# A change to a kernel

A Trainium2 kernel in Tile. Each change is traced through the code before it is run; then its result is given, and at the end why.

## The inputs

From the reference program:

~~~python
D_MODEL = 1024
BATCH = 1
SEQ = 256
DEPTH = 2
N_MIXERS = 2
N_CONV_LAYERS = (DEPTH + 1) // 2
N_ATTN_LAYERS = DEPTH // 2
N_HEADS = 16
HEAD_DIM = D_MODEL // N_HEADS
MOBA_BLOCK = 256
MOBA_TOP_K = 3
Q_CHUNK = 64
CONV_WIDTH = 31
D_FF = 4 * D_MODEL
N_MOD = 6
EPS = 1e-6
kernel_name = "hybrid_conv_moba_adaln_trunk"
_drawn_inputs = setup_inputs
def setup_inputs(seed: int = 0) -> dict:
    key = jax.random.key(seed)
    ks = iter(jax.random.split(key, 32))
    nrm = lambda shape, s: jax.random.normal(next(ks), shape, jnp.float32) * s
    D = D_MODEL
    return {
        "x": nrm((BATCH, SEQ, D), 1.0),
        "c": nrm((BATCH, D), 1.0),
        "ada_w": nrm((DEPTH, D, N_MOD * D), 0.5 * D ** -0.5),
        "ada_b": nrm((DEPTH, N_MOD * D), 0.02),
        "mix_norm_g": 1.0 + nrm((DEPTH, D), 0.1),
        "mlp_norm_g": 1.0 + nrm((DEPTH, D), 0.1),
        "conv_w_in": nrm((N_CONV_LAYERS, D, 2 * D), D ** -0.5),
        "conv_b_in": nrm((N_CONV_LAYERS, 2 * D), 0.02),
        "conv_dw": nrm((N_CONV_LAYERS, CONV_WIDTH, D), CONV_WIDTH ** -0.5),
        "conv_dw_b": nrm((N_CONV_LAYERS, D), 0.02),
        "conv_ln_g": 1.0 + nrm((N_CONV_LAYERS, D), 0.1),
        "conv_ln_b": nrm((N_CONV_LAYERS, D), 0.02),
        "conv_w_out": nrm((N_CONV_LAYERS, D, D), D ** -0.5),
        "conv_b_out": nrm((N_CONV_LAYERS, D), 0.02),
        "attn_w_qkv": nrm((N_ATTN_LAYERS, D, 3 * D), D ** -0.5),
        "attn_q_norm_g": 1.0 + nrm((N_ATTN_LAYERS, HEAD_DIM), 0.1),
        "attn_k_norm_g": 1.0 + nrm((N_ATTN_LAYERS, HEAD_DIM), 0.1),
        "attn_w_o": nrm((N_ATTN_LAYERS, D, D), D ** -0.5),
        "mlp_w1": nrm((DEPTH, D, D_FF), D ** -0.5),
        "mlp_w2": nrm((DEPTH, D_FF, D), D_FF ** -0.5),
    }
def setup_inputs(seed=0):
    import zlib
    import numpy as np
    out = dict(_drawn_inputs(seed))
    spreads = {}
    factors = {'conv_b_in': 8.0,
     'conv_dw_b': 7.632,
     'conv_ln_b': 8.0,
     'conv_b_out': 8.0,
     'attn_q_norm_g': 8.0,
     'attn_k_norm_g': 6.435}
    for name, (base, spread) in spreads.items():
        noise = np.random.default_rng([zlib.crc32(name.encode()), seed]).standard_normal(out[name].shape)
        drawn = base * np.exp(spread * noise) if base else spread * noise
        out[name] = __import__('jax').numpy.asarray(drawn.astype(out[name].dtype))
    for name, factor in factors.items():
        out[name] = (out[name] * factor).astype(out[name].dtype)
    return out
~~~

## The kernel

This version passes the check below.

~~~python
from contextlib import ExitStack
import concourse.bass as bass
import concourse.tile as tile
from concourse import mybir
from concourse.masks import make_identity
from concourse._compat import with_exitstack
F32 = mybir.dt.float32
F32R = mybir.dt.float32r
I32 = mybir.dt.int32
AF = mybir.ActivationFunctionType
OP = mybir.AluOpType
AX = mybir.AxisListType
P = 128
S = 256
D = 1024
KT = D // P
FF = 4096
H = 16
DH = 64
TAPS = 31
EPS = 1e-6
NE = S + 2
PE_CONV = (2, 3, 4, 5, 6, 7)
DVE_CONV = (0, 1)
@with_exitstack
def trunk(ctx, tc, x, c, ada_w, ada_b, mix_g, mlp_g, w_in, b_in, dw, dw_b, ln_g, ln_b, w_out, b_out,
          w_qkv, qn_g, kn_g, w_o, w1, w2, out):
    nc = tc.nc
    sy, act, dve, pool, pe = nc.sync, nc.scalar, nc.vector, nc.gpsimd, nc.tensor
    ctx.enter_context(tc.manual_schedule(engines={mybir.EngineType.PE}))
    const = ctx.enter_context(tc.tile_pool(name="const", bufs=1))
    wp = ctx.enter_context(tc.tile_pool(name="wp", bufs=3))
    work = ctx.enter_context(tc.tile_pool(name="work", bufs=3))
    small = ctx.enter_context(tc.tile_pool(name="small", bufs=4))
    mmp = ctx.enter_context(tc.tile_pool(name="mmp", bufs=4, space=bass.MemoryType.PSUM))
    axp = ctx.enter_context(tc.tile_pool(name="axp", bufs=3, space=bass.MemoryType.PSUM))
    dram = ctx.enter_context(tc.tile_pool(name="dram", bufs=6, space=bass.MemoryType.DRAM))
    def aux(name):
        return axp.tile([P, 512], F32, name=name, tag="ax")
    def held(name):
        return axp.tile([P, 512], F32, name=name, tag="a1", bufs=1)
    def mm_bank(name):
        return mmp.tile([P, 512], F32, name=name, tag="mm")
    clock = [0]
    later = []
    behind = []
    def at(d, f):
        later.append((clock[0] + d, f))
    def tick():
        clock[0] += 1
        due = [x for x in later if x[0] <= clock[0]]
        later[:] = [x for x in later if x[0] > clock[0]]
        for _, f in sorted(due, key=lambda x: x[0]):
            f()
    def drain():
        while later:
            tick()
    def aside(n):
        for _ in range(min(n, len(behind))):
            behind.pop(0)()
    cctx = ExitStack()
    cp = cctx.enter_context(tc.tile_pool(name="conv", bufs=1))
    sp = cctx.enter_context(tc.tile_pool(name="start", bufs=1))
    kctx = ExitStack()
    kp_ = kctx.enter_context(tc.tile_pool(name="keep", bufs=4))
    ident = const.tile([P, P], F32, name="ident")
    make_identity(nc, ident)
    VEC, cols = {}, {}
    def v128(ap):
        return ap.rearrange("l (n p) -> (l n) p", p=P)
    def stage(name, parts, eng):
        rows = sp.tile([P, P], F32, name=name + "r")
        at_ = 0
        for nm, ap, n in parts:
            if ap.shape[-1] == P:
                eng.dma_start(rows[at_:at_ + n, :], ap)
            else:
                for h in range(2):
                    eng.dma_start(rows[at_:at_ + 1, h * DH:(h + 1) * DH], ap)
            VEC[nm] = (name, at_)
            at_ += n
        return rows[:at_]
    def stage_t(name, rows):
        n = rows.shape[0]
        ps = aux("vt")
        pe.transpose(ps[:, :n], rows, ident[:n, :n])
        cols[name] = const.tile([P, n], F32, name=name)
        dve.tensor_copy(cols[name], ps[:, :n])
    def warm_up(n):
        ps = aux("wu")
        for _ in range(n):
            pe.matmul(ps[:, :P], ident, ident, start=True, stop=True)
    def V(name, i=0, n=1):
        t, at_ = VEC[name]
        return cols[t][:, at_ + i:at_ + i + n]
    rows_a = stage("va", [("c", v128(c), 8)], sy)
    xt = sp.tile([P, 2 * 1152], F32, name="xt", tag="xt")[:, :2 * D].rearrange("p (t d) -> p t d", t=2)
    sc0 = wp.tile([P, 2048], F32, name="raw", bufs=5)
    sy.dma_start(sc0, ada_w[0, :, D:D + 256].rearrange("(k p) n -> p k n", p=P))
    for t in range(2):
        sy.dma_start(xt[:, t], x[0, t * P:(t + 1) * P, :])
    warm = small.tile([P, 1], F32, name="warm")
    dve.memset(warm, 0.0)
    act.activation(warm, warm, AF.Sigmoid)
    rows_b = stage("vb", [("mix", v128(mix_g), 16), ("adab", v128(ada_b), 96)], act)
    cond = const.tile([P, KT, 32], F32, name="cond")
    dve.memset(cond, 0.0)
    stage_t("va", rows_a)
    csig = small.tile([P, KT], F32, name="csig")
    act.activation(csig, V("c", 0, KT), AF.Sigmoid)
    dve.tensor_mul(cond[:, :, 0], V("c", 0, KT), csig)
    warm_up(8)
    stage_t("vb", rows_b)
    warm_up(0)
    ones2 = const.tile([P, P], F32, name="ones2")
    pool.memset(ones2, 1.0 / S)
    ones1 = const.tile([P, 1], F32, name="ones1")
    pool.memset(ones1, 1.0)
    onesD = const.tile([P, 1], F32, name="onesD")
    pool.memset(onesD, 1.0 / D)
    hsel = const.tile([P, 32], F32, name="hsel")
    pool.memset(hsel, 0.0)
    for h in range(2):
        pool.memset(hsel[h * DH:(h + 1) * DH, h:h + 1], 1.0 / DH)
    xT = const.tile([P, KT, S], F32, name="xT")
    xh = const.tile([P, KT, NE], F32R, name="xh")
    xl = const.tile([P, KT, NE], F32R, name="xl")
    pool.memset(xh[:, :, S:].bitcast(F32), 0.0)
    pool.memset(xl[:, :, S:].bitcast(F32), 0.0)
    rs_ext = const.tile([P, NE], F32, name="rs_ext")
    pool.memset(rs_ext, 1.0)
    mod = const.tile([P, 2, 6, KT], F32, name="mod")
    gm = const.tile([P, 2, 2, KT], F32, name="gm")
    ones32 = const.tile([P, 32], F32, name="ones32")
    pool.memset(ones32, 1.0)
    sel4 = const.tile([P, 4], F32, name="sel4")
    sel = const.tile([P, 32], F32, name="sel")
    pool.tensor_copy(sel4, ident[:, 0:P:32])
    def rsqrt(v, n):
        y = small.tile([P, 16], F32, name="rsq_y", tag="rsq_y")[:, :n]
        t = small.tile([P, 16], F32, name="rsq_t", tag="rsq_t")[:, :n]
        i = small.tile([P, 16], I32, name="rsq_i", tag="rsq_i")[:, :n]
        dve.tensor_scalar(i, v.bitcast(I32), 1, None, op0=OP.logical_shift_right)
        dve.tensor_scalar(y.bitcast(I32), i, -1.0, float(0x5F3759DF), op0=OP.mult, op1=OP.add)
        for _ in range(3):
            dve.tensor_mul(t, y, y)
            dve.scalar_tensor_tensor(t, t, -0.5, v, op0=OP.mult, op1=OP.mult)
            dve.scalar_tensor_tensor(y, t, 1.5, y, op0=OP.add, op1=OP.mult)
        return y
    def raw():
        return wp.tile([P, 2048], F32, name="raw", bufs=5)
    def load(src):
        r = raw()
        sy.dma_start(r, src)
        return r
    def split(r, pool_kt=3, parts=1):
        wh = wp.tile([P, 2048], F32R, name="wh")
        wl = wp.tile([P, 2048], F32R, name="wl")
        n = 2048 // parts
        for a in range(0, 2048, n):
            act.copy(wh[:, a:a + n], r[:, a:a + n])
            m = a + n - 256 * pool_kt
            if m > a:
                dve.tensor_sub(wl[:, a:m], r[:, a:m], wh[:, a:m].bitcast(F32))
            if pool_kt:
                pool.tensor_tensor(wl[:, m:a + n], r[:, m:a + n], wh[:, m:a + n].bitcast(F32), op=OP.subtract)
        return wh, wl
    def kmajor(src):
        return src.rearrange("(k p) n -> p k n", p=P)
    def mm3(ps, wh, wl, ah, al, start, stop, **kw):
        pe.matmul(ps, wh, ah, start=start, stop=False, **kw)
        pe.matmul(ps, wh, al, start=False, stop=False, **kw)
        pe.matmul(ps, wl, ah, start=False, stop=stop, **kw)
        tick()
    def ada_store(l, v, i0, n, ps):
        m = mod[:, l, v, i0:i0 + n]
        b = V("adab", 48 * l + 8 * v + i0, n)
        if len(ps.shape) == 3:
            dve.tensor_add(m.rearrange("p (a b) -> p a b", a=ps.shape[1]), ps,
                           b.rearrange("p (a b) -> p a b", a=ps.shape[1]))
        else:
            dve.tensor_add(m, ps, b)
        if v in (1, 4):
            g = V("mix" if v == 1 else "mlp", 8 * l + i0, n)
            dve.scalar_tensor_tensor(gm[:, l, v // 4, i0:i0 + n], m, 1.0, g, op0=OP.add, op1=OP.mult)
    def ada_q(l, v, q, r):
        r = r.rearrange("p (k n) -> p k n", k=KT)
        ps = aux("ada")
        for k in range(KT):
            g = k % 4
            pe.matmul(ps[32 * g:32 * g + 32, 0:256], cond[:, k, :], r[:, k, :], start=(k < 4), stop=(k >= 4),
                      tile_position=(0, 32 * g), skip_group_check=True)
        rs = work.tile([P, 256], F32, name="ada_s", bufs=2)
        act.copy(rs, ps[:, :256])
        def fin():
            pc = aux("adac")
            for i in range(2):
                pe.matmul(pc[:, i:i + 1], rs[:, i * P:(i + 1) * P], ones1, start=True, stop=True)
            ada_store(l, v, 2 * q, 2, pc[:, :2])
        return fin
    def gemv4(ps, vec32, r, first, last):
        for g in range(4):
            pe.matmul(ps[32 * g:32 * g + 32, 0:256], vec32, r[:, 256 * g:256 * g + 256], start=first, stop=last,
                      tile_position=(0, 32 * g), skip_group_check=True)
    def gemv4_copy(ps):
        rs = work.tile([P, 256], F32, name="ada_s", bufs=2)
        act.copy(rs, ps[:, :256])
        return rs
    def gemv4_cols(rs):
        pc = aux("adac")
        for i in range(2):
            pe.matmul(pc[:, 4 * i:4 * i + 4], rs[:, i * P:(i + 1) * P], sel4, start=True, stop=True)
        return pc[:, :8].rearrange("p (i g) -> p g i", i=2)
    def colsum(vec, put, d=14):
        ps = aux("cs")
        for g in range(4):
            pe.matmul(ps[32 * g:32 * g + 32, 0:256], ones32, vec[:, 256 * g:256 * g + 256], start=True, stop=True,
                      tile_position=(0, 32 * g), skip_group_check=True)
        rs = gemv4_copy(ps)
        at(d, lambda: put(gemv4_cols(rs)))
    ada_ps = {}
    def ada_load(l, v, kp):
        return load(kmajor(ada_w[l, 2 * kp * P:(2 * kp + 2) * P, v * D:(v + 1) * D]))
    def ada_pe(l, v, kp, r, bank=held):
        if kp == 0:
            ada_ps[l, v] = bank("ada")
        for j in range(2):
            gemv4(ada_ps[l, v], cond[:, 2 * kp + j, :], r[:, 1024 * j:1024 * j + 1024],
                  kp == 0 and j == 0, kp == 3 and j == 1)
        if kp == 3:
            rs = gemv4_copy(ada_ps[l, v])
            return lambda: ada_store(l, v, 0, KT, gemv4_cols(rs))
    def ada_dve(l, v, kp, d=32, r=None):
        r = ada_load(l, v, kp) if r is None else r
        if kp == 0:
            ada_ps[l, v] = work.tile([P, D], F32, name="ada_a", bufs=2)
        for c0 in (0, 512):
            a = ada_ps[l, v][:, c0:c0 + 512]
            for j in range(2):
                k = 2 * kp + j
                w = r[:, 1024 * j + c0:1024 * j + c0 + 512]
                if k == 0:
                    dve.tensor_scalar(a, w, cond[:, k, 0:1], None, op0=OP.mult)
                else:
                    dve.scalar_tensor_tensor(a, w, cond[:, k, 0:1], a, op0=OP.mult, op1=OP.add)
        def fin():
            colsum(ada_ps[l, v], lambda ps: ada_store(l, v, 0, KT, ps))
        if kp == 3:
            at(d, fin)
    xg = cp.tile([P, 2 * 1152], F32, name="xg")
    xnT = xg[:, :KT * S].rearrange("p (k s) -> p k s", k=KT)
    dq = cp.tile([P, KT, 32], F32, name="dq")
    dwT = cp.tile([P, len(DVE_CONV), TAPS], F32, name="dwT")
    def start_x():
        ins = {}
        for t in range(2):
            for i in range(0, KT, 4):
                ps = aux("xtp")
                for j in range(4):
                    pe.transpose(ps[:, j * P:(j + 1) * P], xt[:, t, (i + j) * P:(i + j + 1) * P], ident)
                ins[i] = (act.copy if i else dve.tensor_copy)(xT[:, i:i + 4, t * P:(t + 1) * P],
                                                              ps.rearrange("p (a b) -> p a b", a=4))
        return ins[0].ins, ins[4].ins
    def token_factors():
        ssq = small.tile([P, 2], F32, name="ssq0")
        for t in range(2):
            act.activation(xg[:, t * D:(t + 1) * D], xt[:, t], AF.Square, accum_out=ssq[:, t:t + 1])
        v0 = small.tile([P, 2], F32, name="v0")
        dve.tensor_scalar(v0, ssq, 1.0 / D, EPS, op0=OP.mult, op1=OP.add)
        r0 = rsqrt(v0, 2)
        def spread():
            ps = aux("r0b")
            for t in range(2):
                pe.transpose(ps[:, t * P:(t + 1) * P], r0[:, t:t + 1].to_broadcast([P, P]), ident)
            dve.tensor_copy(r0x, ps[:, :S])
            for i in range(KT):
                dve.tensor_mul(xnT[:, i, :], xT[:, i, :], r0x)
        at(36, spread)
    def conv_loads():
        Dr = sp.tile([P, D], F32, name="Dr")
        pool.memset(Dr, 0.0)
        for j in range(4):
            sy.dma_start(Dr[32 * j:32 * j + (8 if j < 3 else 7), :], dw[0, j::4, :])
        dwr = sp.tile([TAPS, len(DVE_CONV), P], F32, name="dwr")
        pool.dma_start(dwr, dw[0].rearrange("t (i p) -> t i p", p=P)[:, :len(DVE_CONV), :])
        return Dr, dwr
    def conv_consts(Dr, dwr):
        T = work.tile([P, D], F32, name="Tq", tag="ada_a", bufs=2)
        dve.transpose(T, Dr)
        dve.tensor_copy(dq.rearrange("p a (g q) -> p (a g) q", g=4), T.rearrange("p (n q) -> p n q", q=32)[:, :, :8])
        ps = aux("dwp")
        for i in DVE_CONV:
            pe.transpose(ps[:, TAPS * i:TAPS * (i + 1)], dwr[:, i, :], ident[:TAPS, :TAPS])
        n = len(DVE_CONV)
        dve.tensor_copy(dwT.rearrange("p a b -> p (a b)"), ps[:, :n * TAPS])
    UT, last_sg = {}, []
    def glu(i, psa, psg, ba, bg):
        sg = cp.tile([P, S], F32, name="sg", bufs=3)
        act.activation(sg, psg, AF.Sigmoid, bias=bg)
        last_sg[:] = [sg]
        UT[i] = cp.tile([P, 288], F32, **({"name": "u", "bufs": 3} if i in PE_CONV else {"name": f"u{i}"}))
        pool.memset(UT[i][:, 0:TAPS - 1], 0.0)
        dve.scalar_tensor_tensor(UT[i][:, TAPS - 1:TAPS - 1 + S], psa, ba, sg, op0=OP.add, op1=OP.mult)
        if i in PE_CONV:
            pool.memset(UT[i][:, TAPS - 1 + S:], 0.0)
            du = dram.tile([32, 4, 288], F32, name="du")
            sy.dma_start(du.rearrange("c g x -> g c x"), UT[i])
            UT[i] = du
    GW, g_ins = {}, {}
    def conv_load(i):
        du = UT[i]
        n = PE_CONV.index(i)
        if n == 2:
            box["G"] = sp.tile([P, 2 * 1152], F32, name="G2", tag="xt")
        G = (box["G"] if n in (2, 3) else xg)[:, 1152 * (n % 2):1152 * (n % 2 + 1)]
        flat = du.rearrange("c g x -> c (g x)")
        src = bass.AP(tensor=flat.tensor, offset=flat.offset, ap=[[1, 4]] + [list(a) for a in flat.ap])
        g_ins[i] = sy.dma_start(G[:, :1148], src[:, :, :1148]).ins
        G = G.rearrange("p (g x) -> p g x", g=4)
        W = work.tile([P, D], F32, name="W", tag="ada_a", bufs=2).rearrange("p (g q m) -> p g q m", g=4, q=8)
        pool.tensor_tensor(W, dq[:, i].rearrange("p (g q) -> p g q", g=4)[:, :, :, None].to_broadcast([P, 4, 8, 32]),
                           sel[:, None, None, :].to_broadcast([P, 4, 8, 32]), op=OP.mult)
        GW[i] = G, W
    def conv_mm(i, taps, centre=None):
        G, W = GW[i]
        ps = mm_bank("cv")
        for q in range(8):
            for g in range(4):
                pe.matmul(ps[32 * g:32 * g + 32, :S], W[:, g, q, :], G[:, g, 4 * q:4 * q + S],
                          start=(q == 0), stop=(q == 7), tile_position=(0, 32 * g))
        if centre is None:
            act.activation(vT[i], ps[:, :S], AF.Identity, bias=V("dw_b", i))
        else:
            dve.scalar_tensor_tensor(vT[i], ps[:, :S], V("dw_b", i), centre, op0=OP.add, op1=OP.subtract)
            about(i)
        aside(taps)
    def conv_tap(i, t):
        u, v = UT[i], vT[i]
        if t == 0:
            dve.tensor_scalar(v, u[:, 0:S], dwT[:, i, 0:1], V("dw_b", i), op0=OP.mult, op1=OP.add)
        else:
            dve.scalar_tensor_tensor(v, u[:, t:t + S], dwT[:, i, t:t + 1], v, op0=OP.mult, op1=OP.add)
    def load_q(v, q):
        return load(kmajor(ada_w[0, :, v * D + q * 256:v * D + (q + 1) * 256]))
    def load_in(kp, hf):
        r = kp_.tile([P, 2048], F32, name="keep") if hf == 0 else raw()
        for j in range(2):
            sy.dma_start(r[:, 1024 * j:1024 * j + 1024].rearrange("p (a n) -> p a n", a=2),
                         w_in[0, (2 * kp + j) * P:(2 * kp + j + 1) * P, :].rearrange("p (a n) -> p a n", a=2)
                         [:, :, 512 * hf:512 * hf + 512])
        return r
    r0x = sp.tile([P, S], F32, name="r0x")
    def put_h1(i):
        g = gm[:, 0, 0, i:i + 1]
        a = act.activation(xh[:, i, :S], xT[:, i, :], AF.Copy, scale=g)
        b = dve.scalar_tensor_tensor(xl[:, i, :S], xT[:, i, :], g, xh[:, i, :S].bitcast(F32), op0=OP.mult, op1=OP.subtract)
        return a.ins, b.ins
    def put_h2(i):
        h = sp.tile([P, S], F32, name="h", bufs=2)
        act.activation(h, xnT[:, i, :], AF.Identity, bias=mod[:, 0, 0, i:i + 1], scale=gm[:, 0, 0, i:i + 1])
        act.copy(xh[:, i, :S], h)
        dve.tensor_sub(xl[:, i, :S], h, xh[:, i, :S].bitcast(F32))
    def in_mm(kp, wh, wl, outs):
        ns = (0, 4, 1, 5, 2, 6, 3, 7)
        order = [(n, j) for n in ns for j in range(2)] if kp == 3 else [(n, j) for j in range(2) for n in ns]
        for m, (n, j) in enumerate(order):
            i = 2 * kp + j
            o = 1024 * j + n * P
            mm3(outs[n], wh[:, o:o + P], wl[:, o:o + P], xh[:, i, :S], xl[:, i, :S],
                start=(i == 0 and n % 2 == 0), stop=(i == KT - 1), skip_group_check=True)
            if m % 2 == 1:
                aside(1)
    banks = [mm_bank("ci") for _ in range(4)]
    half = [b[:, j * S:(j + 1) * S] for b in banks for j in range(2)]
    rq = {(1, 0): sc0}
    keep = [load_in(0, 0)]
    fin = ada_q(0, 1, 0, rq[1, 0])
    x_ins = start_x()
    fin()
    for i in range(2):
        x_last = put_h1(i)
    pool.tensor_tensor(sel, ident[:, 0:32], ident[:, 32:64], op=OP.add)
    pool.tensor_tensor(sel, sel, ident[:, 64:96], op=OP.add)
    pool.tensor_tensor(sel, sel, ident[:, 96:128], op=OP.add)
    def scale_h(q):
        fin = ada_q(0, 1, q, rq[1, q])
        def go():
            fin()
            for i in (2 * q, 2 * q + 1):
                put_h1(i)
        at(3, go)
    shw = cp.tile([P, D], F32, name="shw")
    def share(c0, k, w):
        a = shw[:, c0:c0 + 512]
        w = w[:, 1024 * (k % 2) + c0:1024 * (k % 2) + c0 + 512]
        m = mod[:, 0, 0, k:k + 1]
        if k == 0:
            dve.tensor_scalar(a, w, m, None, op0=OP.mult)
        else:
            dve.scalar_tensor_tensor(a, w, m, a, op0=OP.mult, op1=OP.add)
    def shift_h(q):
        fin = ada_q(0, 0, q, rq[0, q])
        def go():
            fin()
            for i in (2 * q, 2 * q + 1):
                put_h2(i)
            behind.extend(lambda c0=c0, k=k: share(c0, k, keep[q]) for c0 in (0, 512) for k in (2 * q, 2 * q + 1))
        at(3, go)
    lw = None
    for kp in range(4):
        if kp < 3:
            rq[1, kp + 1] = load_q(1, kp + 1)
            keep.append(load_in(kp + 1, 0))
        else:
            for q in range(3):
                rq[0, q] = load_q(0, q)
            r_h1 = load_in(0, 1)
            rq[0, 3] = load_q(0, 3)
        with tc.issue_after(x_ins[0]), tc.issue_after(x_ins[1]):
            wh, wl = split(keep[kp], 0 if kp < 2 else 3, 2 if kp < 2 else 1)
        if kp < 3:
            at(4, lambda: scale_h(kp + 1))
        else:
            at(4, lambda: shift_h(0))
            at(14, lambda: shift_h(1))
        in_mm(kp, wh, wl, half)
        if kp == 0:
            with tc.issue_after(x_last[0]), tc.issue_after(x_last[1]):
                token_factors()
            rows_c = stage("vc", [("b_in", v128(b_in), 16), ("dw_b", v128(dw_b), 8), ("ln_g", v128(ln_g), 8),
                                  ("ln_b", v128(ln_b), 8), ("b_out", v128(b_out), 8), ("mlp", v128(mlp_g), 16),
                                  ("qn", qn_g, 1), ("kn", kn_g, 1)], pool)
            lw = conv_loads()
    w_h1 = split(r_h1, 3, 2)
    ev = sp.tile([P, 2 * 1152], F32, name="ev", tag="xt")[:, :2 * D].rearrange("p (n s) -> p n s", n=8)
    for b in (0, 2, 1, 3):
        dve.tensor_tensor(ev[:, 2 * b:2 * b + 2, :], banks[b].rearrange("p (a s) -> p a s", a=2),
                          r0x[:, None, :].to_broadcast([P, 2, S]), op=OP.mult)
    banks = [mm_bank("ci") for _ in range(4)]
    half2 = [b[:, j * S:(j + 1) * S] for b in banks for j in range(2)]
    stage_t("vc", rows_c)
    bias0 = const.tile([P, 2, 4], F32, name="bias0")
    vT, box = {}, {}
    def shares(pc):
        for a in range(2):
            dve.tensor_add(bias0[:, a].rearrange("p (a b) -> p a b", a=2), pc[:, 2 * a:2 * a + 2],
                           V("b_in", 8 * a, 4).rearrange("p (a b) -> p a b", a=2))
        kctx.close()
        vp = box["vp"] = cctx.enter_context(tc.tile_pool(name="convw", bufs=1))
        vt = vp.tile([P, KT, S], F32, name="vT")
        for i in range(KT):
            vT[i] = vt[:, i, :]
        for i in (0, 1, 2, 3):
            glu(i, ev[:, i, :], ev[:, 4 + i, :], bias0[:, 0, i:i + 1], bias0[:, 1, i:i + 1])
        for i in (2, 3):
            conv_load(i)
        behind.extend(lambda i=i, t=t: conv_tap(i, t) for i in DVE_CONV for t in range(TAPS))
    at(4, lambda: shift_h(2))
    at(20, lambda: shift_h(3))
    def shares_sum():
        aside(100)
        at(5, lambda: colsum(shw, shares, 5))
    at(28, shares_sum)
    for kp in range(4):
        wh, wl = w_h1
        if kp < 3:
            w_h1 = split(load_in(kp + 1, 1), 4, 2)
        in_mm(kp, wh, wl, half2)
        if kp == 0:
            conv_consts(*lw)
    for i in range(4, 8):
        glu(i, half2[i - 4], half2[i], V("b_in", i), V("b_in", 8 + i))
    act.activation(warm, last_sg[0][:, 0:1], AF.Silu)
    def w_out_load(kp):
        return load(kmajor(w_out[0, 2 * kp * P:(2 * kp + 2) * P, :]))
    wo = [split(w_out_load(kp), 5) for kp in range(2)]
    r = {}
    for kp in range(2):
        r[2, kp] = ada_load(0, 2, kp)
    fin = {}
    def ada0(v, kp):
        fin[v] = ada_pe(0, v, kp, r[v, kp])
    vp = box["vp"]
    m0 = vp.tile([P, S], F32, name="m0")
    order = (2, 3, 0, 1, 4, 5, 6, 7)
    lnsq = {}
    def about(i):
        lnsq[i] = vp.tile([P, S], F32, name="sq", bufs=4)
        act.activation(lnsq[i], vT[i], AF.Square)
    def sums(n):
        for z, i in enumerate(order[n:n + 2]):
            for g, src in ((2 * z, vT[i]), (2 * z + 1, lnsq[i])):
                pe.matmul(vps[32 * g:32 * g + 32, :S], ones32, src, start=(n == 0), stop=(n == 6),
                          tile_position=(0, 32 * g), skip_group_check=True)
    conv_load(4)
    conv_load(5)
    with tc.issue_after(g_ins[5]):
        for kp in (2, 3):
            r[2, kp] = ada_load(0, 2, kp)
    for kp in range(2):
        ada0(2, kp)
    conv_mm(2, 4)
    conv_load(6)
    conv_mm(3, 4)
    conv_load(7)
    mps = aux("mean")
    for n in range(2):
        pe.matmul(mps[:, :S], ones2, vT[order[n]], start=(n == 0), stop=(n == 1))
    act.copy(m0, mps[:, :S])
    with tc.issue_after(g_ins[7]):
        for kp in range(4):
            r[4, kp] = ada_load(0, 4, kp)
    conv_mm(4, 8, m0)
    ada0(2, 2)
    ada0(2, 3)
    for i in (2, 3):
        dve.tensor_sub(vT[i], vT[i], m0)
        about(i)
    conv_mm(5, 12, m0)
    fin[2]()
    aside(100)
    for i in (0, 1):
        dve.tensor_sub(vT[i], vT[i], m0)
        about(i)
    conv_mm(6, 0, m0)
    vps = mm_bank("var")
    sums(0)
    sums(4)
    conv_mm(7, 0, m0)
    sums(2)
    ada0(4, 0)
    sums(6)
    rs = gemv4_copy(vps)
    ada0(4, 1)
    pc = aux("lnc")
    for t in range(2):
        pe.matmul(pc[:, 4 * t:4 * t + 4], rs[:, t * P:(t + 1) * P], sel4, start=True, stop=True)
    ada0(4, 2)
    pc = pc[:, :8].rearrange("p (t z m) -> p t z m", t=2, z=2)
    vv = small.tile([P, 2, 2], F32, name="vv")
    dve.tensor_copy(vv, pc[:, :, 0, :])
    dve.tensor_add(vv, vv, pc[:, :, 1, :])
    mean, var = small.tile([P, 2], F32, name="mean"), small.tile([P, 2], F32, name="lnv")
    dve.tensor_scalar(mean, vv[:, :, 0], 1.0 / D, None, op0=OP.mult)
    dve.tensor_scalar(var, vv[:, :, 1], 1.0 / D, EPS, op0=OP.mult, op1=OP.add)
    m2 = small.tile([P, 2], F32, name="m2")
    dve.tensor_mul(m2, mean, mean)
    dve.tensor_sub(var, var, m2)
    rl = rsqrt(var, 2)
    mps = aux("mps")
    for t in range(2):
        pe.transpose(mps[:, t * P:(t + 1) * P], mean[:, t:t + 1].to_broadcast([P, P]), ident)
    mb = vp.tile([P, S], F32, name="mb")
    act.copy(mb, mps[:, :S])
    ada0(4, 3)
    rps = aux("rps")
    for t in range(2):
        pe.transpose(rps[:, t * P:(t + 1) * P], rl[:, t:t + 1].to_broadcast([P, P]), ident)
    fin[4]()
    lp = cctx.enter_context(tc.tile_pool(name="lnout", bufs=1))
    yh = lp.tile([P, KT, S], F32R, name="yh")
    yl = lp.tile([P, KT, S], F32R, name="yl")
    ysplit = {}
    for i in range(KT):
        pool.tensor_tensor(vT[i], vT[i], mb, op=OP.subtract)
        dve.tensor_mul(vT[i], vT[i], rps[:, :S])
        y = vp.tile([P, S], F32, name="sq", bufs=4)
        act.activation(yh[:, i, :], vT[i], AF.Silu, bias=V("ln_b", i), scale=V("ln_g", i))
        act.activation(y, vT[i], AF.Silu, bias=V("ln_b", i), scale=V("ln_g", i))
        ysplit[i] = dve.tensor_sub(yl[:, i, :], y, yh[:, i, :].bitcast(F32))
    act.activation(warm, y[:, 0:1], AF.Exp)
    gqk = const.tile([P, 1], F32, name="gqk")
    dve.scalar_tensor_tensor(gqk, V("qn"), DH ** -0.5, V("kn"), op0=OP.mult, op1=OP.mult)
    def residual_bias():
        gb = small.tile([P, KT], F32, name="gb")
        dve.tensor_mul(gb, mod[:, 0, 2, :], V("b_out", 0, 8))
        for i in range(KT):
            dve.tensor_scalar(xT[:, i, :], xT[:, i, :], gb[:, i:i + 1], None, op0=OP.add)
    at(16, residual_bias)
    r3 = [ada_load(0, 3, kp) for kp in range(4)]
    wo.append(split(w_out_load(2), 5))
    for kp in range(4):
        with tc.issue_after(ysplit[2 * kp].ins):
            ada_dve(0, 3, kp, 33, r=r3[kp])
    def norm_prep(l, m, i, acc):
        if i == 0:
            act.activation(acc, xT[:, i, :], AF.Square)
        else:
            q = work.tile([P, S], F32, name="nsq")
            act.activation(q, xT[:, i, :], AF.Square)
            (pool if i < 6 else dve).tensor_tensor(acc, acc, q, op=OP.add)
        g = gm[:, l, m, i:i + 1]
        act.activation(xh[:, i, :S], xT[:, i, :], AF.Copy, scale=g)
        dve.scalar_tensor_tensor(xl[:, i, :S], xT[:, i, :], g, xh[:, i, :S].bitcast(F32), op0=OP.mult, op1=OP.subtract)
    def norm_shift(l, v):
        sh = mod[:, l, v, :]
        act.copy(xh[:, :, S], sh)
        dve.tensor_sub(xl[:, :, S], sh, xh[:, :, S].bitcast(F32))
    def norm_scale(acc):
        box = []
        def sums():
            ps = aux("nss")
            for t in range(2):
                pe.matmul(ps[:, t:t + 1], acc[:, t * P:(t + 1) * P], onesD, start=True, stop=True)
            v = small.tile([P, 2], F32, name="nv")
            dve.tensor_scalar(v, ps[:, :2], EPS, None, op0=OP.add)
            box.append(rsqrt(v, 2))
        def spread():
            ps = aux("nrs")
            for t in range(2):
                pe.transpose(ps[:, t * P:(t + 1) * P], box[0][:, t:t + 1].to_broadcast([P, P]), ident)
            dve.tensor_copy(rs_ext[:, :S], ps[:, :S])
        at(17, sums)
        at(36, spread)
    def kouter(src, ah, al, gate, l, m, ready=()):
        banks = [mm_bank("ko") for _ in range(4)]
        o8 = [b[:, j * S:(j + 1) * S] for b in banks for j in range(2)]
        for kp in range(4):
            wh, wl = ready[kp] if kp < len(ready) else split(load(kmajor(src[2 * kp * P:(2 * kp + 2) * P, :])))
            if kp == 3:
                drain()
            nj = [(n, j) for j in range(2) for n in range(8)] if kp < 3 else [(n, j) for n in range(8) for j in range(2)]
            for n, j in nj:
                i = 2 * kp + j
                o = 1024 * j + n * P
                mm3(o8[n], wh[:, o:o + P], wl[:, o:o + P], ah[:, i, :], al[:, i, :],
                    start=(i == 0 and n % 2 == 0), stop=(i == KT - 1), skip_group_check=True)
        acc = work.tile([P, S], F32, name="acc", bufs=2)
        norm_shift(l, 3)
        for n in range(KT):
            dve.scalar_tensor_tensor(xT[:, n, :], o8[n], gate[:, n:n + 1], xT[:, n, :], op0=OP.mult, op1=OP.add)
            norm_prep(l, m, n, acc)
        norm_scale(acc)
    kouter(w_out[0], yh, yl, mod[:, 0, 2, :], 0, 1, wo)
    cctx.close()
    def evict(ps, t):
        dve.tensor_mul(t, ps[:, :NE], rs_ext)
    def six(splits, name, finish):
        w = [splits(b) for b in range(2)]
        ps = [mm_bank(name) for _ in range(4)]
        kf = [(k, f) for k in range(4) for f in range(3)] + [(k, 3) for k in range(4)]
        kf += [(k, f) for k in range(4, KT) for f in range(4)]
        for k, f in kf:
            o = 256 * k + P * (f % 2)
            wh, wl = w[f // 2]
            mm3(ps[f][:, :NE], wh[:, o:o + P], wl[:, o:o + P], xh[:, k, :], xl[:, k, :],
                start=(k == 0), stop=(k == KT - 1))
        wh, wl = splits(2)
        for j in range(2):
            ps.append((held, aux)[j](name))
            for k in range(KT):
                o = 256 * k + P * j
                mm3(ps[4 + j][:, :NE], wh[:, o:o + P], wl[:, o:o + P], xh[:, k, :], xl[:, k, :],
                    start=(k == 0), stop=(k == KT - 1))
        for f in range(6):
            finish(ps[f], f)
    def mlp(l, slots):
        def fill():
            for f in slots.pop(0) if slots else ():
                f()
        with tc.tile_pool(name=f"mlp{l}", bufs=1) as mp:
            sh = mp.tile([P, FF // P, S], F32R, name="sh")
            sl = mp.tile([P, FF // P, S], F32R, name="sl")
            def finish(ps, f):
                t = mp.tile([P, NE], F32, name="tx", bufs=3)
                evict(ps, t)
                s = mp.tile([P, S], F32, name="s2", bufs=4)
                act.activation(s, t[:, :S], AF.Relu, bias=t[:, S:S + 1])
                act.activation(s, s, AF.Square)
                dve.tensor_copy(sh[:, f, :], s)
                dve.tensor_sub(sl[:, f, :], s, sh[:, f, :].bitcast(F32))
            def w1_split(b):
                return split(load(kmajor(w1[l, :, b * 256:(b + 1) * 256])), 0)
            six(w1_split, "m1", finish)
            for _ in range(3):
                fill()
            for b in range(3, FF // 256):
                wh, wl = w1_split(b)
                for j in range(2):
                    f = 2 * b + j
                    ps = mm_bank("m1")
                    for k in range(KT):
                        o = 256 * k + P * j
                        mm3(ps[:, :NE], wh[:, o:o + P], wl[:, o:o + P], xh[:, k, :], xl[:, k, :],
                            start=(k == 0), stop=(k == KT - 1))
                    finish(ps, f)
                fill()
            def put_out(n):
                po = aux("ot")
                for t in range(2):
                    pe.transpose(po[:, t * P:(t + 1) * P], xT[:, n, t * P:(t + 1) * P], ident)
                o = mp.tile([P, S], F32, name="ot", bufs=2)
                act.copy(o, po[:, :S])
                sy.dma_start(out[0, :, n * P:(n + 1) * P].rearrange("(t p) n -> p t n", p=P),
                             o.rearrange("p (t n) -> p t n", t=2))
            if l == 0:
                acc = work.tile([P, S], F32, name="acc", bufs=2)
            for b in range(D // 256):
                ps = [mm_bank("m2") for _ in range(2)]
                for kc in range(4):
                    wh, wl = split(load(kmajor(w2[l, kc * D:(kc + 1) * D, b * 256:(b + 1) * 256])), 0)
                    for j in range(2):
                        for k in range(KT):
                            o = 256 * k + P * j
                            kk = kc * KT + k
                            mm3(ps[j][:, :S], wh[:, o:o + P], wl[:, o:o + P], sh[:, kk, :], sl[:, kk, :],
                                start=(kk == 0), stop=(kk == FF // P - 1))
                        if kc < 3:
                            continue
                        n = 2 * b + j
                        dve.scalar_tensor_tensor(xT[:, n, :], ps[j][:, :S], mod[:, l, 5, n:n + 1],
                                                 xT[:, n, :], op0=OP.mult, op1=OP.add)
                        if l == 0:
                            norm_prep(1, 0, n, acc)
                        else:
                            at(4, lambda n=n: put_out(n))
                    fill()
            if l == 0:
                norm_shift(1, 0)
                norm_scale(acc)
            else:
                drain()
    seq = [[(0, 5), (1, 1)], [(1, 0), (1, 2), (1, 4), (1, 3)]]
    slots = [[] for _ in range(32)]
    for half, vs in enumerate(seq):
        fs = [lambda l=l, v=v, q=q: ada_dve(l, v, q) for l, v in vs for q in range(4)]
        for n, f in enumerate(fs):
            slots[(1 if half == 0 else 15) + n * 15 // len(fs)].append(f)
    mlp(0, slots)
    with tc.tile_pool(name="attn", bufs=1) as ap:
        dist = ap.tile([P, 384], F32, name="dist")
        pool.iota(dist[:, 0:128], pattern=[[1, 128]], base=0, channel_multiplier=-1, allow_small_or_imprecise_dtypes=True)
        pool.iota(dist[:, 128:384], pattern=[[1, 256]], base=-128, channel_multiplier=-1,
                  allow_small_or_imprecise_dtypes=True)
        for a, w, base in ((0, 128, 0), (128, 256, 128)):
            pool.affine_select(dist[:, a:a + w], dist[:, a:a + w], pattern=[[-1, w]], base=base, channel_multiplier=1,
                               compare_op=OP.is_ge, fill=-1e30)
        slopes = ap.tile([P, H], F32, name="slopes")
        for h in range(H):
            pool.memset(slopes[:, h:h + 1], 2.0 ** (-8.0 * (h + 1) / H))
        oh = ap.tile([P, KT, S], F32R, name="oh")
        ol = ap.tile([P, KT, S], F32R, name="ol")
        qt = (slice(0, 128), slice(128, 384))
        class Heads:
            def __init__(self, b):
                self.b, self.tx, self.p, self.pT = b, {}, {}, {}
            def plan(self, t):
                ts = (2, 5, 11, 24, 26, (30, 40), (52, 70), (60, 78)) if self.b < 3 else (1, 11, 15, 27, 24, (31, 38), (47, 55), (55, 63))
                at(t + ts[0], self.squares)
                at(t + ts[1], self.stats)
                at(t + ts[2], self.norms)
                at(t + ts[3], self.keys)
                at(t + ts[4], self.values)
                for j in range(2):
                    at(t + ts[5][j], lambda j=j: self.scores(j))
                    at(t + ts[6][j], lambda j=j: self.turn(j))
                    at(t + ts[7][j], lambda j=j: self.product(j))
            def squares(self):
                tx = self.tx
                self.q = [ap.tile([P, S], F32, name="q", bufs=4) for _ in range(2)]
                self.k = [ap.tile([P, S], F32, name="k", bufs=4) for _ in range(2)]
                self.sq = {}
                for z, dst in ((0, self.q), (1, self.k)):
                    for j in range(2):
                        t = tx[z, j]
                        sq = self.sq[2 * z + j] = ap.tile([P, S], F32, name="asq", bufs=4)
                        act.activation(sq, t[:, :S], AF.Square, bias=t[:, S:S + 1])
                        dve.tensor_scalar(dst[j], t[:, :S], t[:, S:S + 1], None, op0=OP.add)
            def stats(self):
                st = aux("st")
                for g in range(4):
                    pe.matmul(st[32 * g:32 * g + 32, :S], hsel, self.sq[g], start=True, stop=True,
                              tile_position=(0, 32 * g), skip_group_check=True)
                self.sr = ap.tile([P, S], F32, name="sr", bufs=2)
                act.copy(self.sr, st[:, :S])
            def norms(self):
                st = aux("stt")
                for tt in range(2):
                    pe.transpose(st[:, tt * P:(tt + 1) * P], self.sr[:, tt * P:(tt + 1) * P], ident)
                vs = small.tile([P, 16], F32, name="vs")
                dve.tensor_scalar(vs.rearrange("p (g t h) -> p t g h", g=4, t=2),
                                  st[:, :S].rearrange("p (t g h) -> p t g h", t=2, g=4)[:, :, :, 0:2], EPS, None,
                                  op0=OP.add)
                self.r = rsqrt(vs, 16)
                self.rb = ap.tile([P, 8, DH], F32, name="rb", bufs=2)
                dve.tensor_copy(self.rb, self.r[:, 8:16, None].to_broadcast([P, 8, DH]))
            def values(self):
                pvt = aux("pvt")
                for j in range(2):
                    t = self.tx[2, j]
                    v = ap.tile([P, S], F32, name="v", bufs=4)
                    act.activation(v, t[:, :S], AF.Identity, bias=t[:, S:S + 1])
                    for tt in range(2):
                        pe.transpose(pvt[:, (2 * j + tt) * P:(2 * j + tt + 1) * P], v[:, tt * P:(tt + 1) * P], ident)
                self.vt = ap.tile([P, 4, P], F32, name="vt", bufs=2)
                act.copy(self.vt.rearrange("p a b -> p (a b)"), pvt)
            def keys(self):
                kb = aux("kb")
                for n in range(4):
                    pe.transpose(kb[:, n * P:(n + 1) * P], self.rb[:, 2 * n:2 * n + 2, :].rearrange("p a b -> p (a b)"),
                                 ident)
                for j in range(2):
                    dve.scalar_tensor_tensor(self.k[j], self.k[j], gqk, kb[:, j * S:(j + 1) * S],
                                             op0=OP.mult, op1=OP.mult)
            def scores(self, j):
                hd = 4 * self.b + 2 * j
                bias = ap.tile([P, 2, 384], F32, name="bias", bufs=2)
                ss = [aux("ss") for _ in range(2)]
                q, k = self.q[j], self.k[j]
                for tt in range(2):
                    for h in range(2):
                        hs = slice(h * DH, (h + 1) * DH)
                        pe.matmul(ss[h][:, qt[tt]], q[hs, tt * P:(tt + 1) * P], k[hs, 0:(tt + 1) * P],
                                  start=(tt == 0), stop=(tt == 1), skip_group_check=True)
                p = self.p[j] = ap.tile([P, 2, 384], F32, name="p", bufs=2)
                mx = small.tile([P, 4], F32, name="mx")
                sm = small.tile([P, 4], F32, name="sm")
                for h in range(2):
                    pool.tensor_tensor(bias[:, h], dist, slopes[:, hd + h:hd + h + 1].to_broadcast([P, 384]), op=OP.mult)
                    for tt in range(2):
                        o = 4 * j + 2 * tt + h
                        dve.scalar_tensor_tensor(p[:, h, qt[tt]], ss[h][:, qt[tt]], self.r[:, o:o + 1],
                                                 bias[:, h, qt[tt]], op0=OP.mult, op1=OP.add)
                for tt in range(2):
                    dve.tensor_reduce(mx[:, 2 * tt:2 * tt + 2], p[:, :, qt[tt]], axis=AX.X, op=OP.max, negate=True)
                    for h in range(2):
                        o = 2 * tt + h
                        act.activation(p[:, h, qt[tt]], p[:, h, qt[tt]], AF.Exp, bias=mx[:, o:o + 1],
                                       accum_out=sm[:, o:o + 1])
                dve.reciprocal(sm, sm)
                for h in range(2):
                    for tt in range(2):
                        o = 2 * tt + h
                        dve.tensor_scalar(p[:, h, qt[tt]], p[:, h, qt[tt]], sm[:, o:o + 1], None, op0=OP.mult)
            def turn(self, j):
                self.pT[j] = ap.tile([P, 2, 384], F32, name="pT", bufs=2)
                for h in range(2):
                    pt = aux("pt")
                    for n in range(3):
                        pe.transpose(pt[:, n * P:(n + 1) * P], self.p[j][:, h, n * P:(n + 1) * P], ident)
                    act.copy(self.pT[j][:, h], pt[:, :384])
            def product(self, j):
                ps = aux("po")[:, :S]
                for n in range(2):
                    for h in range(2):
                        hs = slice(h * DH, (h + 1) * DH)
                        pT = self.pT[j][:, h, 0:256] if n == 0 else self.pT[j][:, h, 256:384]
                        pe.matmul(ps[hs, n * P:], self.vt[:, 2 * j + n, hs], pT, start=(n == 0),
                                  stop=(n == 1), skip_group_check=True)
                i = 2 * self.b + j
                act.copy(oh[:, i, :], ps)
                dve.tensor_sub(ol[:, i, :], ps, oh[:, i, :].bitcast(F32))
        for b in range(4):
            hb = Heads(b)
            def take(ps, n):
                t = hb.tx[n // 2, n % 2] = ap.tile([P, NE], F32, name="tqkv", bufs=8)
                evict(ps, t)
            def qkv_split(z):
                return split(load(kmajor(w_qkv[0, :, z * D + b * 256:z * D + (b + 1) * 256])), 5)
            if b == 0:
                six(qkv_split, "qkv", take)
                hb.plan(0)
            for z in range(3 if b == 0 else 0, 3):
                wh, wl = qkv_split(z)
                if z == 2:
                    hb.plan(7 if b < 3 else 0)
                for j in range(2):
                    ps = mm_bank("qkv")
                    for k in range(KT):
                        o = 256 * k + P * j
                        mm3(ps[:, :NE], wh[:, o:o + P], wl[:, o:o + P], xh[:, k, :], xl[:, k, :],
                            start=(k == 0), stop=(k == KT - 1))
                    take(ps, 2 * z + j)
        kouter(w_o[0], oh, ol, mod[:, 1, 2, :], 1, 1)
    mlp(1, [[]] * 6 + [[lambda q=q: ada_dve(1, 5, q)] for q in range(4)])
_INS = ["x", "c", "ada_w", "ada_b", "mix_norm_g", "mlp_norm_g", "conv_w_in", "conv_b_in", "conv_dw", "conv_dw_b",
        "conv_ln_g", "conv_ln_b", "conv_w_out", "conv_b_out", "attn_w_qkv", "attn_q_norm_g", "attn_k_norm_g",
        "attn_w_o", "mlp_w1", "mlp_w2"]
_OUTS = [((1, 256, 1024), "float32")]
def kernel(**inputs):
    import numpy as np
    import concourse.bacc as bacc
    from concourse.bass_utils import run_bass_kernel_spmd
    nc = bacc.Bacc("TRN2", target_bir_lowering=False, num_devices=1)
    arrays, args = {}, []
    for name in _INS:
        a = np.ascontiguousarray(inputs[name])
        arrays[f"in_{name}_dram"] = a
        args.append(nc.dram_tensor(f"in_{name}_dram", a.shape, mybir.dt.from_np(a.dtype), kind="ExternalInput").ap())
    for i, (shape, dtype) in enumerate(_OUTS):
        args.append(nc.dram_tensor(f"out_{i}_dram", shape, mybir.dt.from_np(np.dtype(dtype)), kind="ExternalOutput").ap())
    with tile.TileContext(nc) as tc:
        trunk(tc, *args)
    r = run_bass_kernel_spmd(nc, [arrays], core_ids=[0])
    return r.results[0]["out_0_dram"]
~~~

## The check

Each version is built for the chip and then run in the instruction-level simulator with its race detector on. The run must end, and the outputs must be finite and agree with the reference within bounds. A version can fail by a data race, a semaphore race, a deadlock, NaN or inf, wrong values, a read of memory that it has not written, or a refusal by the build. The simulator fills memory that was never written with NaN and refuses most reads of bytes that still belong to an earlier tile. Tile gives a tile its slot at its first write; tiles of one tag take their slots in the order in which the code first writes them, while other ready work may be reordered; a deadlock over slots is found when the kernel is built. The race detector takes semaphore waits and drains, with what follows from them, as order. Queue order serves between TensorE's matmuls and transposes, except in the row-tile case below; on another engine it does not order a compute instruction's write after an earlier compute instruction's read, whatever the distance. It also counts as data races, when nothing orders them, two engines on one PSUM bank and 32-partition quadrant, reads included; two matmuls from different row tiles of one tiling mode into one bank and quadrant; and two Pool instructions in which different Q7 cores both read or both write the same 16 partitions, the cores being counted from each operand's start partition. A wait on an engine's compute instruction covers its earlier compute instructions. Most reads of SBUF or PSUM bytes last written under another tensor's name are refused, padding included.

## Change 1, to the kernel above

~~~diff
--- before.py
+++ after.py
@@ -725,7 +725,7 @@
     for half, vs in enumerate(seq):
         fs = [lambda l=l, v=v, q=q: ada_dve(l, v, q) for l, v in vs for q in range(4)]
         for n, f in enumerate(fs):
-            slots[(1 if half == 0 else 15) + n * 15 // len(fs)].append(f)
+            slots[(2 if half == 0 else 14) + n * 16 // len(fs)].append(f)
     mlp(0, slots)
     with tc.tile_pool(name="attn", bufs=1) as ap:
         dist = ap.tile([P, 384], F32, name="dist")
~~~

### Trace

1. The diff has one hunk.
   - The slot formula `(1 if half == 0 else 15) + n * 15 // len(fs)` becomes `(2 if half == 0 else 14) + n * 16 // len(fs)`.
   - It moves the calls `ada_dve(l, v, q)` among the 32 lists of `slots` that `mlp(0, slots)` consumes.
   - Touched in consequence: tag `ada_a` (bufs=2) of `work`, tag `raw` (bufs=5), `ada_s` (bufs=2), the `ax` PSUM banks, and the trace times of the writes to `mod` and `gm`. No shape or PSUM size changes.

2. Index range.
   - Half 0 has `len(fs)` = 8, so the index is 2 + 2n: 2, 4, 6, 8 for (0,5) and 10, 12, 14, 16 for (1,1).
   - Half 1 has 16 entries, so the index is 14 + n: (1,0) at 14–17, (1,2) at 18–21, (1,4) at 22–25, (1,3) at 26–29.
   - Previously half 0 gave 1, 2, 4, 6, 8, 10, 12, 14 and half 1 gave 15, 15, 16, ..., 29.
   - The largest index is 29 < 32, so no list access fails.

3. When each slot runs.
   - After `six`, `for _ in range(3): fill()` pops 0, 1, 2. The loop `for b in range(3, FF // 256)` has 13 trips and pops 3–15. The w2 loop has 4 × 4 trips and pops 16–31.
   - That is 32 pops, so every call runs.
   - Slot 16 is popped after b=0, kc=0 of w2. Each trip holds 2 × 8 = 16 `mm3` calls, hence 16 ticks.

4. Are more than two `ada_a` tiles live?
   - (0,5) ends at slot 8, and its `at(d, fin)` with d=32 reads the tile two trips later, at slot 10. (1,1) opens at 10 and (1,0) at 14, so two are live.
   - In slot 14, half 0 was appended first: (1,1) kp=2, then (1,0) kp=0. `ada_ps` is keyed by (l, v), so the two sums do not mix.
   - (1,2) opens at slot 18. The `colsum` of (1,1) is traced 32 ticks after slot 16, on the last `mm3` of kc=2, before that trip's `fill()` pops slot 18. The last reader precedes the new first write, and `colsum` depends on nothing of (1,2). No slot cycle arises.

5. Is (0,5) ready for its reader `mod[:, l, 5, n:n + 1]` at b=0, kc=3?
   - Its last part runs at slot 8; colsum comes 32 ticks later, the store 14 after that, 46 ticks in all. This ends during the trip after slot 10, far ahead of slot 19. Closed.

6. Is (1,1) ready for its reader?
   - The reader is `norm_prep(1, 0, n, acc)`, which takes `g = gm[:, l, m, i:i + 1]`, that is `gm[:, 1, 0, n]`. The writer is `ada_store` for v=1: `dve.scalar_tensor_tensor(gm[:, l, v // 4, i0:i0 + n], ...)` with 1 // 4 = 0.
   - Call the clock T when slot 16 runs `ada_dve(1, 1, 3)`. `at(32, fin)` is due at T+32.
   - kc=1 takes ticks T+1 to T+16, kc=2 takes T+17 to T+32. On T+32 `fin` calls `colsum`, whose default `d=14` puts the store at T+46.
   - kc=3, j=0 takes T+33 to T+40. Immediately after its k loop, `if kc < 3: continue` no longer skips, n = 0, and `norm_prep(1, 0, 0, acc)` is traced at T+40.
   - The store comes at T+46, inside j=1's k loop. So the read of `gm[:, 1, 0, 0:1]` precedes its first write by six ticks.
   - Before the edit, (1,1) ended at slot 14, so its store was traced in the trip before slot 17, ahead of kc=3.

7. Could an earlier write fill that column?
   - `gm = const.tile([P, 2, 2, KT], ...)` has no memset. Only `ada_store` writes it; (0,1) and (0,4) fill the l=0 half, and (1,4) fills `gm[:, 1, 1]`.
   - (1,1) is the only writer of `gm[:, 1, 0, :]`. Tile derives order from the traced sequence, so the later store becomes a write after a read and cannot supply it.
   - Readers are `act.activation(xh[:, i, :S], xT[:, i, :], AF.Copy, scale=g)` and the `scalar_tensor_tensor` into `xl`. Both take the unwritten column on all 128 partitions.

8. Remaining readers.
   - n=1 is traced at T+48, after the store. `norm_shift(1, 0)` follows all of w2, with (1,0) ended at slot 17. (1,3) still ends at slot 29, and its reader is in the later `kouter`.
   - `ada_s` copies stay consecutive. The `raw` loads gain at most one extra in slots 14 and 16, each consumed by its own DVE ops.

9. Weighing.
   - One certain fault on every schedule: layer 1's first norm gain column is read before it is written. Its bytes hold the simulator's NaN fill and would poison `xh[:, 0]` and everything after. The cause is a never-written read, met before any output is compared; a report as plain NaN is the second possibility.
   - No race or deadlock was found ahead of it. The forecast is failure by a read of unwritten memory.

Verdict before the run: it reads memory that it has not written, or goes out of bounds (chance of passing: 3 in 100).

### Result

The version read memory that it had not written, or went out of bounds.

~~~text
RuntimeError: Attempt to read data for sbuf tensor gm_145 (id: 25) accessed memory that's uninitialized
~~~

## Trying a fix

Step 6 found it: `gm_145` is `gm`, whose column `gm[:, 1, 0, 0:1]` is read at T+40 and stored at T+46. The repair keeps starts 2 and 14 and half 1's factor 16; factor 14 for half 0 puts (1,1)'s last part in slot 14.

~~~diff
--- before.py
+++ after.py
@@ -726,5 +726,5 @@
         fs = [lambda l=l, v=v, q=q: ada_dve(l, v, q) for l, v in vs for q in range(4)]
         for n, f in enumerate(fs):
-            slots[(2 if half == 0 else 14) + n * 16 // len(fs)].append(f)
+            slots[(2 if half == 0 else 14) + n * (14 if half == 0 else 16) // len(fs)].append(f)
     mlp(0, slots)
     with tc.tile_pool(name="attn", bufs=1) as ap:
~~~

Half 0 now uses slots 2, 3, 5, 7, 9, 10, 12, 14. The store of (1,1) falls 46 ticks after slot 14, before slot 17 and so before kc=3. (0,5)'s sum is read before slot 9, so only (1,1) and (1,0) hold `ada_a` tiles from slot 14 on, and (1,1) is read before (1,2) opens at 18. Slot 14 still carries two `raw` loads; no size changes. A hidden second fault is unlikely. Chance of passing: 94 in 100.

The patched version passed the check.

The pass confirms that gain column 0 is filled before `norm_prep` reads it, and that nothing else the check sees fails; the patched version was not run on a chip. The patch cures the fault by tracing the store earlier. It gives up half 0's factor 16, so that half ends at slot 14, as before the change. A smaller `d` for (1,1) would be another place to mend, untested.

## Why change 1 failed

The rule that decides is the check's refusal of a read of memory that was never written. Tile derives dependencies from the traced sequence, so a store traced later cannot feed an earlier read. Before the change, (1,1) ended at slot 14, which put its store in kc=1, ahead of every gain read in kc=3. A chip would be harmed too (not run): the same instruction order would scale by whatever the bytes hold.

The trace in hindsight. Step 6 decided it, with step 7 showing that no other write fills the column. Recounted, the 13 trips of the loop over b from 3 pop slots 3 to 15, so slot 16 is the first that the w2 loop pops, after b=0, kc=0. The old indices 1, 2, 4, 6, 8, 10, 12, 14 and 15, 15, 16 to 29 also hold. The message settles step 9's doubt whether plain NaN would be reported instead. In the patched version step 4's count of two live `ada_a` tiles still holds.

To carry over. When work that fills a table is moved to a later slot of a tick-driven schedule, add its deferred delays to the slot's clock and compare the final store's trace time with that of the first reader, because Tile takes dependencies from the traced order.
